# A change to a kernel

A Trainium2 kernel in raw Bass. Each change is traced through the code before it is run; then its result is given, and at the end why.

## The inputs

From the reference program:

~~~python
D_MODEL = 1024
BATCH = 1
SEQ = 256
DEPTH = 2
CTX_LEN = 256
GRID_W = 64
N_MOD = 6
CONV_DIM = 512
CONV_K = 31
MLA_HEADS = 8
Q_LORA = 384
KV_LORA = 256
QK_NOPE = 64
QK_ROPE = 32
V_HEAD = 64
QK_HEAD = QK_NOPE + QK_ROPE
AXIS_PAIRS = QK_ROPE // 4
ROPE_THETA = 10000.0
SOFTMAX_SCALE = 1.0 / math.sqrt(QK_HEAD)
Q_BLOCK = 128
GMLP_DIM = 512
GMLP_GROUPS = 8
GMLP_GROUP_DIM = GMLP_DIM // GMLP_GROUPS
CHUNK = 128
N_BRANCH = 3
COL_Q = 2 * CONV_DIM
COL_KV = COL_Q + Q_LORA
COL_KR = COL_KV + KV_LORA
COL_GM = COL_KR + QK_ROPE
COL_GATE = COL_GM + 2 * GMLP_DIM
IN_DIM = COL_GATE + N_BRANCH * D_MODEL
D_FF = 2816
N_EXPERTS = 8
TOP_K = 2
D_FF_EXPERT = 3584
MOE_BLOCK = 128
N_DENSE_LAYERS = (DEPTH + 1) // 2
N_MOE_LAYERS = DEPTH // 2
RMS_EPS = 1e-6
LN_EPS = 1e-5
kernel_name = "hybrid_conv_mla_gmlp_moe_dit"
~~~

The reference program's inputs, by name, type and shape:

~~~text
x: float32 [1, 256, 1024]
c: float32 [1, 1024]
ctx: float32 [1, 256, 1024]
c_ctx: float32 [1024]
w_mod: float32 [2, 1024, 6144]
b_mod: float32 [2, 6144]
norm_g: float32 [2, 4, 1024]
w_in: float32 [2, 1024, 5792]
b_gate: float32 [2, 3072]
conv_dw: float32 [2, 31, 512]
conv_db: float32 [2, 512]
conv_ln_g: float32 [2, 512]
conv_ln_b: float32 [2, 512]
w_conv_out: float32 [2, 512, 1024]
q_norm_g: float32 [2, 384]
w_uq: float32 [2, 384, 768]
kv_norm_g: float32 [2, 256]
w_ukv: float32 [2, 256, 1024]
w_attn_out: float32 [2, 512, 1024]
gmlp_ln_g: float32 [2, 512]
gmlp_ln_b: float32 [2, 512]
w_spatial: float32 [2, 8, 128, 128]
b_spatial: float32 [2, 8, 128]
w_gmlp_out: float32 [2, 512, 1024]
w_out: float32 [2, 1024, 1024]
ffn_w13: float32 [1, 1024, 5632]
ffn_w2: float32 [1, 2816, 1024]
router_w: float32 [1, 1024, 8]
moe_w13: float32 [1, 8, 1024, 7168]
moe_w2: float32 [1, 8, 3584, 1024]
~~~

## The kernel

This version passes the check below. Parts that the changes do not touch are left out, as marked.

~~~python
from contextlib import ExitStack
import numpy as np
import concourse.bass as bass
from concourse import mybir
F32 = mybir.dt.float32
F32R = mybir.dt.float32r
I32 = mybir.dt.int32
U32 = mybir.dt.uint32
ACT = mybir.ActivationFunctionType
ALU = mybir.AluOpType
AX = mybir.AxisListType
P = 128
D = 1024
KD = D // P
LAT = 256
TOK = 512
LAYERS = 2
HEADS = 8
QK_HEAD = 96
NOPE = 64
VH = 64
# ... lines 22 to 26 left out
FF_TILES = FF // P
FF_GROUPS = (8, 8, 6)
EXPERTS = 8
FFE = 3584
SLOTS = 128
# ... lines 32 to 39 stand in the diff
LN_EPS = 1e-5
PARAMS = (("b_mod", 48), ("norm_g", 32), ("b_gate", 24), ("conv_dw", 4 * TAPS), ("conv_db", 4),
          ("conv_ln_g", 4), ("conv_ln_b", 4), ("q_norm_g", 3), ("kv_norm_g", 2), ("gmlp_ln_g", 4),
          ("gmlp_ln_b", 4))
PCOL = {}
# ... lines 45 to 49 left out
HN = FFE // NB
KQ = HN // P
STEPS = []
for _q in range(1, NB + 1):
    STEPS += [("a", _q, 0), ("turn", _q - 1, 0)]
    if _q == 1:
        STEPS.append(("scatter", 0, 0))
# ... lines 57 to 72 left out
ESPLIT = 6
# ... lines 74 to 76 left out
VECS = 6
MOD_START = 2 * KD
MOD_A = 3
MOD_B = 8
MODS = [(L, g, k) for L in range(LAYERS) for g in range(VECS) for k in range(KD)]
MOD_COL = 256
# ... lines 83 to 102 stand in the diff
        for s in ("gv", "gu"):
            for i in range(4):
                chunks.append((s, L, i))
                accs.append((s, L, i))
        for f in range(8):
            for key, fed in [(("gate", L, f, b), [("gate", L, f, b)]) for b in range(3)] + [
                    (("br", L, f), [("br", L, f, 0), ("br", L, f, 1)]), (("brg", L, f), [("br", L, f, 2)])]:
                chunks.append(key)
                accs += fed
        for f in range(8):
            chunks.append(("out", L, f))
            accs.append(("out", L, f))
        if L == 0:
            k0 = 0
            for g, n in enumerate(FF_GROUPS):
                for k in range(k0, k0 + n):
                    for s in ("fa", "fg"):
# ... lines 120 to 129 left out
CHUNK, ACC, PART = plan()
# ... lines 131 to 137 left out
    def next(self, s, k=1):
        self.n[s] = self.n.get(s, 0) + k
        return self.n[s]
def build(nc, A, out):
    with ExitStack() as ctx:
# ... lines 143 to 155 left out
        rope = place("rope", [P, LAT], F32)
# ... lines 157 to 160 left out
        rstd = place("rstd", [P, TOK], F32)
# ... lines 162 to 181 left out
        ah = place("ah", [P, KD, TOK], F32R)
        al = place("al", [P, KD, TOK], F32R)
# ... lines 184 to 193 left out
        cnh = place("cnh", [P, 5, TOK], F32R)
        cnl = place("cnl", [P, 5, TOK], F32R)
# ... lines 196 to 204 left out
        c32 = place("c32", [P, 5, TOK], F32, w1)
        sq5 = place("sq5", [P, 5, TOK], F32, w1 + 10240)
        csig = place("csig", [P, 2, TOK], F32, w1 + 20480)
        krt = place("krt", [P, 2, TOK], F32, w1 + 24576)
        kT = place("kT", [QK_HEAD, HEADS, TOK], F32, w1)
        V = place("V", [P, 4, HEADS * VH], F32, w1 + 16384)
# ... lines 211 to 277 left out
        before = place("before", [P, 17], F32)
# ... lines 279 to 300 left out
        const_landed = sem("const_landed")
# ... lines 302 to 308 left out
        chunk_used = sem("chunk_used")
        part = sem("part")
# ... lines 311 to 330 left out
        norm_t = sem("norm_t")
        x_hi = sem("x_hi")
        x_lo = sem("x_lo")
        sub_ready = sem("sub_ready")
        sig_ready = sem("sig_ready")
# ... lines 336 to 384 left out
        def p_(L, name, i=0, n=1):
            c = PCOL[name] + i
            return par[L][:, c:c + n]
# ... lines 388 to 411 left out
        def taken(eng, key):
            a = ACC[key]
            eng.wait_ge(acc_free[a % 2], a // 2 + 1)
        n_const = 2
        block = ctx.enter_context(nc.Block())
        @block.sync
        def _(sp):
# ... lines 419 to 433 left out
            for c in range(total):
                for i in range(3):
                    if c == CHUNK[("out", 1, 2 * i + 2)]:
                        sp.wait_ge(chunk_used, CHUNK[("gate", 1, 7, 2)] + 1)
# ... lines 438 to 441 left out
                if c == RAW - 1:
                    sp.dma_start(ident[:], A["ident"]).then_inc(const_landed, 16)
                    sp.dma_start(rope[:], A["rope"]).then_inc(const_landed, 16)
# ... lines 445 to 450 left out
            sp.wait_ge(chunk_used, total)
            sp.dma_start(iota[:], A["iota"]).then_inc(const_landed, 16)
            sp.dma_start(rc[:], A["rc"]).then_inc(const_landed, 16)
            sp.dma_start(rw[:], A["rw"]).then_inc(const_landed, 16)
# ... lines 455 to 474 left out
            for half in range(2):
                sp.wait_ge(fin_ready, KD // 2 * (half + 1))
                ks = slice(KD // 2 * half, KD // 2 * (half + 1))
                sp.dma_start(out[:, ks, :], hres[:, ks, 0:LAT]).then_inc(out_landed, 16)
            sp.wait_ge(out_landed, 32)
        @block.gpsimd
        def _(pool):
# ... lines 482 to 484 left out
            pool.wait_ge(chunk_used, CHUNK[("brg", 0, 7)] + 1)
            for i in range(VECS * KD):
                if i == MOD_B - 1:
                    pool.wait_ge(chunk_used, CHUNK[("out", 0, 0)] + 1)
# ... lines 489 to 491 left out
            pool.wait_ge(chunk_used, len(CHUNK))
# ... lines 493 to 496 left out
        def _(pe):
            n = Counts()
            def mm3(dst, wh, wl, xh, xl, first, last):
                pe.matmul(dst, wh, xh, start=first, stop=False, skip_group_check=True)
                pe.matmul(dst, wh, xl, start=False, stop=False, skip_group_check=True)
                return pe.matmul(dst, wl, xh, start=False, stop=last, skip_group_check=True)
            def weights(key):
                c = CHUNK[key]
                pe.wait_ge(w_lo, c + 1)
                return whi[c % SPLIT], wlo[c % SPLIT]
            def bank(key):
                a = ACC[key]
                if a >= 2:
                    pe.wait_ge(acc_free[a % 2], a // 2)
                return acc_bank[a % 2]
            def column_tile(key, xh, xl, nk, ntok, off=0, acc=None, wait_x=None, signal=chunk_used):
                wh, wl = weights(key)
                b = bank(acc or key)
                for k in range(nk):
                    if wait_x is not None:
                        pe.wait_ge(x_lo, wait_x[k])
                    cols = slice(off + k * P, off + (k + 1) * P)
# ... lines 519 to 532 stand in the diff
                if n.n.get(sumsq_psum):
                    pe.wait_ge(std_ready, n.n[sumsq_psum])
            def add_squares(x, ntok, first, last):
                w = ntok // 4
                for j in range(4):
# ... lines 538 to 540 left out
            def spread_roots(ntok):
                w = ntok // 4
                pe.wait_ge(rs_ready, n.next(rs_ready))
                for j in range(4):
                    mm = pe.matmul(RB[:, j * w:(j + 1) * w], sel8[:, 2 * j:2 * j + 1].broadcast_to([P, P]),
                                   rstd[:, 0:w], start=True, stop=True, skip_group_check=True)
                mm.then_inc(rb_psum, 1)
            def sum_squares(nk, src, ntok, quarters=False):
                stat_bank()
                if quarters:
                    for k in range(nk):
                        pe.wait_ge(sq_ready, n.next(sq_ready))
                        mm = add_squares(src(k), ntok, k == 0, k == nk - 1)
                    mm.then_inc(sumsq_psum, 1)
                    n.next(sumsq_psum)
                    return
                for k in range(nk):
                    pe.wait_ge(sq_ready, n.next(sq_ready))
                    mm = pe.matmul(STAT[:, 0:ntok], ones[:], src(k), start=(k == 0), stop=(k == nk - 1))
                mm.then_inc(sumsq_psum, 1)
                n.next(sumsq_psum)
# ... lines 562 to 590 left out
            xl_seen = 0
            for L in range(LAYERS):
# ... lines 593 to 604 left out
                else:
# ... lines 606 to 614 left out
                            mm.then_inc(sumsq_psum, 1)
                        mod_chunk()
                    n.next(sumsq_psum)
                    spread_roots(TOK)
                    turn_rows(2 * VECS - 2)
# ... lines 620 to 637 stand in the diff
                    for k in range(2):
# ... lines 639 to 654 stand in the diff
                    for hh_ in range(2):
                        b = bank(("uq", L, j, hh_))
                        for k in range(3):
                            cols = slice((k * 2 + hh_) * P, (k * 2 + hh_ + 1) * P)
                            mm = mm3(b[:, 0:nq], wh[:, cols], wl[:, cols], cnh[:, 2 + k, 0:nq],
                                     cnl[:, 2 + k, 0:nq], k == 0, k == 2)
                        mm.then_inc(chunk_used if hh_ else part, 1)
# ... lines 662 to 668 stand in the diff
                        pe.wait_ge(exp_ready, base_u + u - 1)
                    lo, hi = keys_of(t)
                    pe.matmul(sc_bank[u % 2][:, 0:hi - lo], qT_of(j)[:, h, t * P:(t + 1) * P],
                              kT[:, 2 * j + h, lo:hi], start=True, stop=True).then_inc(sc_ready, 1)
                def turn(u):
# ... lines 674 to 676 left out
                        pe.wait_ge(pt_ready, base_u + u)
                    for i in range((hi - lo) // P):
                        mm = pe.transpose(TB[:, i * P:(i + 1) * P], pr[:, u % 2, i * P:(i + 1) * P], ident[:])
                    mm.then_inc(pt_psum, 1)
                def values(u):
# ... lines 682 to 687 stand in the diff
                    for i in range(nk):
                        mm = pe.matmul(o_bank[u % 2][:, 0:VH], pT[:, u % 2, i * P:(i + 1) * P],
                                       V[:, lo // P + i, (2 * j + h) * VH:(2 * j + h + 1) * VH],
                                       start=(i == 0), stop=(i == nk - 1))
                    mm.then_inc(o_psum, 1)
                def outputs(j):
                    pe.wait_ge(o_ready, base_u + (j + 1) * pair_units(L))
                    b = bank(("ot", L, j))
                    for t in range(nq // P):
# ... lines 697 to 708 stand in the diff
                        turn(s - 2)
                    if output_pair(L, s) is not None:
                        outputs(output_pair(L, s))
                    if 3 <= s <= len(units) + 2:
                        values(s - 3)
                    if s and query_pair(L, s) is not None:
                        queries(query_pair(L, s))
# ... lines 716 to 719 left out
                for i in range(4):
                    column_tile(("gv", L, i), ah, al, KD, nq)
                for i in range(4):
                    column_tile(("gu", L, i), ah, al, KD, nq)
# ... lines 724 to 758 left out
                for f in range(8):
# ... lines 760 to 763 left out
                    if f == 0:
                        pe.wait_ge(x_lo, xl_seen)
# ... lines 766 to 768 left out
                xw = [xl_seen + k + 1 for k in range(KD)]
                xl_seen += KD
                for f in range(8):
                    column_tile(("out", L, f), mh, ml, KD, nq, wait_x=xw if f == 0 else None)
# ... lines 773 to 796 left out
                else:
                    spread_roots(nq)
                    sum_squares(KD, lambda k: t16[:, k, 0:nq], nq, quarters=True)
                    spread_roots(nq)
                if L == 0:
                    xw = [xl_seen + k + 1 for k in range(KD)]
                    xl_seen += KD
                    k0 = 0
# ... lines 805 to 811 stand in the diff
                            if k < 2 * KD:
                                mod_chunk()
                            if k in (KD + 2, 2 * KD + 2):
                                turn_rows(VECS + 1 + k // KD)
                        xw2 = [xl_seen + i + 1 for i in range(ng)]
                        xl_seen += ng
                        for f in range(8):
                            column_tile(("f2", g, f), hh, hl, ng, TOK, wait_x=xw2 if f == 0 else None)
# ... lines 820 to 828 left out
            pe.wait_ge(const_landed, 16 * (n_const + 3))
# ... lines 830 to 864 left out
            def product13(which, it, c, count):
                if count is not None:
                    pe.wait_ge((silu_done, h_done)[which], count)
                for k in range(KD):
                    if k % 4 == 0:
                        pe.wait_ge(e_lo, it * EN + (c + k // 4 + 1))
                    wh, wl = ehi[(c + k // 4) % ESPLIT], elo[(c + k // 4) % ESPLIT]
                    cols = slice(k % 4 * HN, (k % 4 + 1) * HN)
# ... lines 873 to 889 left out
            def scatter(it, last):
                pe.wait_ge(y_lo, it * 2 + 1)
                for m in (3,) if last else range(3):
# ... lines 893 to 896 left out
                    cols = slice(half * 512, half * 512 + 512)
# ... lines 898 to 900 left out
            def iteration(it, steps):
                c = EPRE
                for kind, q, half in steps:
# ... lines 904 to 916 left out
                    elif kind == "w2":
# ... lines 918 to 922 left out
                        wh, wl = ehi[c % ESPLIT], elo[c % ESPLIT]
                        for k in range(KQ):
                            cols = slice(k * 512, (k + 1) * 512)
# ... lines 926 to 948 left out
        def _(act):
            n = Counts()
            hi_done = [0]
            def round_to(c_last):
                while hi_done[0] <= min(c_last, len(CHUNK) - 1):
                    c = hi_done[0]
                    act.wait_ge(raw_landed[c % RAW], 16 * (c // RAW + 1))
                    if c >= SPLIT:
                        act.wait_ge(chunk_used, c - SPLIT + 1)
                    nc.scalar.copy(whi[c % SPLIT][:], raw[c % RAW][:]).then_inc(w_hi, 1)
                    hi_done[0] += 1
            def chain(ins):
                ins.then_inc(act_chain, 1)
                act.wait_ge(act_chain, n.next(act_chain))
            def await_acc(key, chunk=None):
                round_to(CHUNK[chunk or key] + 2)
                act.wait_ge(chunk_used, CHUNK[chunk or key] + 1)
                return acc_bank[ACC[key] % 2], acc_free[ACC[key] % 2]
            def await_part(key, chunk):
                round_to(CHUNK[chunk] + 1)
                act.wait_ge(part, PART[key] + 1)
                return acc_bank[ACC[key] % 2], acc_free[ACC[key] % 2]
# ... lines 971 to 975 left out
            def root(ntok, inv_n, which):
                act.wait_ge(sumsq_psum, n.next(sumsq_psum))
                nc.scalar.activation(std[:, 0:ntok], STAT[:, 0:ntok], ACT.Sqrt, bias=eps[:, which:which + 1],
                                     scale=inv_n).then_inc(std_ready, 1)
            def affine_hi(which, ntok, dst, chunks_at=()):
                for k in range(KD):
                    if k in chunks_at:
                        round_to(hi_done[0])
                    for lo, hi, s in streams(ntok):
                        act.wait_ge(norm_t, n.next(norm_t))
# ... lines 986 to 992 left out
            def round_e(it, c):
# ... lines 994 to 996 left out
                nc.scalar.copy(ehi[c % ESPLIT][:], eraw[c % ERAW][:]).then_inc(e_hi, 1)
            def copy_rows(v):
# ... lines 999 to 1001 left out
                nc.scalar.copy(modrow[v % 2][:], mod_bank(v)).then_inc(mod_rows, 1)
# ... lines 1003 to 1005 left out
            for L in range(LAYERS):
                nq = live(L)
                if L == 0:
# ... lines 1009 to 1014 left out
                    round_to(0)
                    affine_hi(0, TOK, ah, (1, 6))
                else:
                    pre_squares(True)
                    root_quarters(TOK)
                    copy_rows(2 * VECS - 2)
                    copy_rows(2 * VECS - 1)
                    affine_hi(0, TOK, ah)
                def low_rank(t, name, ntok):
                    b, free = await_acc((name, L))
# ... lines 1025 to 1030 stand in the diff
                nc.scalar.copy(krt[64:96, 0, LAT:TOK], b[64:96, LAT:TOK]).then_inc(sig_ready, 1)
                for t in range(3):
                    low_rank(2 + t, f"q{t}", nq)
                def low_norm(tiles, ntok, g_name):
# ... lines 1035 to 1065 stand in the diff
                    act.wait_ge(const_landed, 16 * n_const)
                def take_queries(j):
                    for hh_ in range(2):
                        key = ("uq", L, j, hh_)
                        b, free = (await_acc if hh_ else await_part)(key, ("uq", L, j))
# ... lines 1071 to 1081 stand in the diff
                        act.wait_ge(pt_psum, base_u + u + 1)
                        if base_u + u >= 2:
                            act.wait_ge(o_psum, base_u + u - 1)
                        nc.scalar.copy(pT[:, u % 2, 0:hi - lo], TB[:, 0:hi - lo]).then_inc(pt_ready, 1)
                    if s < len(units):
# ... lines 1087 to 1103 left out
                    if out_j is not None:
                        b = acc_bank[ACC[("ot", L, out_j)] % 2]
                        nc.scalar.copy(oh[:, out_j, 0:nq], b[:, 0:nq]).then_inc(x_hi, 1)
                    if s and query_pair(L, s) is not None:
                        take_queries(query_pair(L, s))
                for i in range(4):
                    b, free = await_acc(("gv", L, i))
                    nc.scalar.activation(vT[:, i, 0:nq], b[:, 0:nq], ACT.Gelu_apprx_tanh).then_inc(free, 1)
                for i in range(4):
                    b, free = await_acc(("gu", L, i))
                    nc.scalar.activation(uT[:, i, 0:nq], b[:, 0:nq], ACT.Gelu_apprx_tanh).then_inc(free, 1)
# ... lines 1115 to 1120 left out
                    if i == 2:
                        for k in range(4):
                            act.wait_ge(norm_t, n.next(norm_t))
                            nc.scalar.activation(vT[:, k, 0:nq], vT[:, k, 0:nq], ACT.Identity,
                                                 bias=p_(L, "gmlp_ln_b", k),
                                                 scale=p_(L, "gmlp_ln_g", k)).then_inc(vt_ready, 1)
                round_to(CHUNK[("gu", L, 3)] + 2)
                for c in range(nq // P):
                    act.wait_ge(vt_psum, n.next(vt_psum))
                    nc.scalar.copy(vtok[:, c, :], TB[:]).then_inc(vtok_ready, 1)
# ... lines 1131 to 1133 left out
                for i in range(4):
                    act.wait_ge(sp_done, 4 * L + i + 1)
                    nc.scalar.copy(gmh[:, i, 0:nq], uT[:, i, 0:nq]).then_inc(x_hi, 1)
                for f in range(8):
                    for b_ in range(3):
                        b, free = await_acc(("gate", L, f, b_))
                        nc.scalar.activation(gsig[:, b_, 0:nq], b[:, 0:nq], ACT.Sigmoid,
                                             bias=p_(L, "b_gate", 8 * b_ + f)).then_inc(free, 1)
                        if (f, b_) == (0, 0):
                            root(nq, 1.0 / CONV, 1)
                        if (f, b_) == (0, 1):
                            for i in range(4):
                                act.wait_ge(norm_t, n.next(norm_t))
                                nc.scalar.activation(vT[:, i, 0:nq], cacc[:, i, 0:nq], ACT.Silu,
                                                     bias=p_(L, "conv_ln_b", i),
                                                     scale=p_(L, "conv_ln_g", i)).then_inc(vt_ready, 1)
                                act.wait_ge(vt_ready, 8 * L + 4 + i + 1)
                                nc.scalar.copy(uch[:, i, 0:nq], vT[:, i, 0:nq]).then_inc(x_hi, 1)
                    round_to(CHUNK[("brg", L, f)] + 2)
                    act.wait_ge(norm_t, n.next(norm_t))
                    nc.scalar.copy(mh[:, f, 0:nq], msum[:, f % 2, 0:nq]).then_inc(x_hi, 1)
                for f in range(8):
                    b, free = await_acc(("out", L, f))
                    nc.scalar.copy(y16[:, f, 0:nq], b[:, 0:nq]).then_inc(free, 1)
                    act.wait_ge(free, ACC[("out", L, f)] // 2 + 1)
# ... lines 1159 to 1169 left out
                if L == 0:
# ... lines 1171 to 1174 left out
                    for g, ng in enumerate(FF_GROUPS):
                        for i in range(ng):
                            k = k0 + i
                            b, free = await_acc(("fa", k))
                            if k >= 2:
                                taken(act, ("fg", k - 2))
                            nc.scalar.activation(fsil[:, k % 2, :], b[:], ACT.Silu).then_inc(free, 1)
                            round_to(CHUNK[("fg", k)] + 2)
                            taken(act, ("fg", k))
                            nc.scalar.copy(hh[:, i, :], fh[:, k % 2, :]).then_inc(x_hi, 1)
                            if k in (KD, 2 * KD):
                                copy_rows(VECS + 1 + k // KD)
                        for f in range(8):
                            b, free = await_acc(("f2", g, f))
                            if g == 2:
                                act.wait_ge(free, ACC[("f2", g, f)] // 2 + 1)
# ... lines 1191 to 1197 left out
            for k in range(KD):
                act.wait_ge(norm_t, n.next(norm_t))
# ... lines 1200 to 1202 left out
            nc.scalar.copy(lgT[:], MISC[0:8, 0:LAT]).then_inc(lgt_ready, 1)
# ... lines 1204 to 1213 left out
            def copy_slots(k):
                act.wait_ge(st_psum, k)
                nc.scalar.copy(STr[:], MISC[:, 0:2 * P].rearrange("p (t s) -> p t s", t=2)).then_inc(st_ready, 1)
# ... lines 1217 to 1238 left out
            def iteration(it, steps):
                c = EPRE
                for kind, q, half in steps:
                    if (kind, half) == ("scatter", 1):
                        copy_slots(it + 2)
                    elif kind == "turn":
                        act.wait_ge(hT_psum, it * NB + (q + 1))
                        nc.scalar.copy(hTh[:], ps[4][:].rearrange("p (k s) -> p k s", k=KQ)).then_inc(hT_hi, 1)
# ... lines 1247 to 1273 left out
        def _(dve):
# ... lines 1275 to 1277 left out
            def rest_to(c_last):
                while lo_done[0] <= min(c_last, len(CHUNK) - 1):
                    c = lo_done[0]
                    dve.wait_ge(w_hi, c + 1)
                    dve.tensor_tensor(wlo[c % SPLIT][:], raw[c % RAW][:], whi[c % SPLIT][:].bitcast(F32),
                                      ALU.subtract).then_inc(w_lo, 1)
                    lo_done[0] += 1
            def chain(ins):
                ins.then_inc(dve_chain, 1)
                dve.wait_ge(dve_chain, n.next(dve_chain))
            def await_acc(key, chunk=None):
                rest_to(CHUNK[chunk or key] + 2)
                dve.wait_ge(chunk_used, CHUNK[chunk or key] + 1)
                return acc_bank[ACC[key] % 2], acc_free[ACC[key] % 2]
            def await_part(key, chunk):
                rest_to(CHUNK[chunk] + 1)
                dve.wait_ge(part, PART[key] + 1)
                return acc_bank[ACC[key] % 2], acc_free[ACC[key] % 2]
            def invert(ntok):
                dve.wait_ge(std_ready, n.next(std_ready))
                chain(dve.reciprocal(rstd[:, 0:ntok], std[:, 0:ntok]))
            def invert_quarters(ntok):
                dve.wait_ge(std_ready, n.next(std_ready))
                dve.reciprocal(rstd[:, 0:ntok // 4], std[:, 0:ntok // 4]).then_inc(rs_ready, 1)
                dve.wait_ge(rb_psum, n.next(rb_psum))
            def lo_of(dst, x, hi_part):
                dve.wait_ge(x_hi, n.next(x_hi))
                dve.tensor_tensor(dst, x, hi_part.bitcast(F32), ALU.subtract).then_inc(x_lo, 1)
            def modulated(which, ntok, dst_h, dst_l, chunks_at=()):
                sts = streams(ntok)
                for k in range(KD + 1):
                    if k in chunks_at:
                        rest_to(lo_done[0])
                    if k < KD:
                        for lo, hi, s in sts:
                            dve.scalar_tensor_tensor(t16[:, k, lo:hi], hres[:, k, lo:hi],
                                                     modc[:, 2 * which, s, k:k + 1], RB[:, lo:hi],
                                                     ALU.mult, ALU.mult).then_inc(norm_t, 1)
                    if k and dst_l is not None:
                        for i, (lo, hi, s) in enumerate(sts):
# ... lines 1318 to 1322 left out
                            if i == len(sts) - 1:
                                ins.then_inc(x_lo, 1)
# ... lines 1325 to 1334 left out
            def taps(count):
                for _ in range(count):
                    if not taps_left:
                        return
                    L, i, t = min(taps_left[:2], key=lambda x: (x[2], x[1]))
                    taps_left.remove([L, i, t])
                    if t + 1 < TAPS:
                        taps_left.insert(0, [L, i, t + 1])
                    ns = live(L) // LAT
                    src = up[:, i, 0:ns, t:t + LAT]
                    acc = cacc[:, i, 0:ns * LAT].rearrange("p (s t) -> p s t", s=ns)
                    w = p_(L, "conv_dw", TAPS * i + t)
                    if t == 0:
                        ins = dve.tensor_scalar(acc, src, w, p_(L, "conv_db", i), ALU.mult, ALU.add)
                    else:
                        dve.wait_ge(tap_done[i], (TAPS - 1) * L + t)
                        ins = dve.scalar_tensor_tensor(acc, src, w, acc, ALU.mult, ALU.add)
                    ins.then_inc(tap_done[i] if t < TAPS - 1 else conv_sum, 1)
            def modulation(L, lo, hi):
                dve.wait_ge(modcol_done, VECS * L + hi // 8)
                cols = column_bank(VECS * L + lo // 8)[:, MOD_COL:MOD_COL + 96].rearrange("p (m s) -> p s m", s=2)
# ... lines 1356 to 1360 left out
                for s in range(2):
                    for w in range(2):
                        scale, gate = slice(24 * w + 8, 24 * w + 16), slice(24 * w + 16, 24 * w + 24)
                        if lo <= scale.start < hi:
                            chain(dve.scalar_tensor_tensor(modc[:, 2 * w, s, :], modT[:, s, scale], 1.0,
                                                           p_(L, "norm_g", 16 * w, 8), ALU.add, ALU.mult))
                        if lo <= gate.start < hi:
                            chain(dve.tensor_tensor(modc[:, 2 * w + 1, s, :], modT[:, s, gate],
                                                    p_(L, "norm_g", 16 * w + 8, 8), ALU.mult))
# ... lines 1370 to 1372 left out
            for L in range(LAYERS):
# ... lines 1374 to 1377 left out
                    modulation(0, 0, 16)
                    dve.wait_ge(xt_landed, 16)
                modulated(0, TOK, ah, al, (1, 2, 8) if L == 0 else ())
                if L:
# ... lines 1382 to 1409 stand in the diff
                    dve.tensor_tensor(up[:, i, 0:ns, PAD:PAD + LAT],
                                      b[:, 0:nq].rearrange("p (s t) -> p s t", s=ns),
                                      csig[:, i % 2, 0:nq].rearrange("p (s t) -> p s t", s=ns),
# ... lines 1413 to 1425 stand in the diff
                    for hh_ in range(2):
                        key = ("uq", L, j, hh_)
                        b, free = (await_acc if hh_ else await_part)(key, ("uq", L, j))
                        dve.wait_ge(sig_ready, n.next(sig_ready))
                        chain(dve.tensor_tensor(rstd[64:96, 0:LAT], b[96:128, 0:LAT], rope[96:128, :], ALU.mult))
                        chain(dve.tensor_tensor(rstd[64:96, LAT:TOK], b[64:96, 0:LAT], rope[64:96, :], ALU.mult))
# ... lines 1432 to 1440 stand in the diff
                        dve.wait_ge(sc_ready, base_u + s + 1)
                        chain(dve.tensor_reduce(rowmax[:, i:i + 1], sc_bank[i][:, 0:hi - lo], AX.X, ALU.max))
                        dve.tensor_scalar(negmax[:, i:i + 1], rowmax[:, i:i + 1], -SCALE, None,
                                          ALU.mult).then_inc(negmax_ready, 1)
# ... lines 1445 to 1450 left out
                    taps(TAPS_UNIT[L])
# ... lines 1452 to 1464 left out
                def centre(x):
                    chain(dve.tensor_scalar(rstd[:, 0:nq], STAT[:, 0:nq], 1.0 / CONV, None, ALU.mult))
                    for i in range(4):
                        dve.tensor_tensor(x[:, i, 0:nq], x[:, i, 0:nq], rstd[:, 0:nq], ALU.subtract).then_inc(sub_ready, 1)
# ... lines 1469 to 1476 left out
                for i in range(4):
                    dve.tensor_tensor(vT[:, i, 0:nq], vT[:, i, 0:nq], rstd[:, 0:nq], ALU.mult).then_inc(norm_t, 1)
# ... lines 1479 to 1485 left out
                for i in range(4):
# ... lines 1487 to 1492 left out
                    dve.tensor_tensor(uT[:, i, 0:nq], uT[:, i, 0:nq], msum[:, i % 2, 0:nq], ALU.mult).then_inc(sp_done, 1)
# ... lines 1494 to 1497 left out
                for i in range(4):
                    dve.tensor_tensor(cacc[:, i, 0:nq], cacc[:, i, 0:nq], rstd[:, 0:nq], ALU.mult).then_inc(norm_t, 1)
# ... lines 1500 to 1502 left out
                for f in range(8):
# ... lines 1504 to 1506 left out
                    for b_ in range(3):
                        key = ("br", L, f, b_)
                        b, free = (await_part(key, ("br", L, f)) if b_ == 0 else
                                   await_acc(key, (("br", L, f) if b_ == 1 else ("brg", L, f))))
                        if b_ == 0:
                            for gb in range(3):
                                taken(dve, ("gate", L, f, gb))
                            dve.tensor_tensor(m0, b[:, 0:nq], gsig[:, 0, 0:nq], ALU.mult).then_inc(free, 1)
                        else:
                            dve.tensor_tensor(gsig[:, b_, 0:nq], b[:, 0:nq], gsig[:, b_, 0:nq],
                                              ALU.mult).then_inc(free, 1)
                        dve.wait_ge(free, ACC[key] // 2 + 1)
                    chain(dve.tensor_tensor(m0, m0, gsig[:, 1, 0:nq], ALU.add))
                    dve.tensor_tensor(m0, m0, gsig[:, 2, 0:nq], ALU.add).then_inc(norm_t, 1)
# ... lines 1521 to 1526 left out
                if L == 0:
# ... lines 1528 to 1530 left out
                    for g, ng in enumerate(FF_GROUPS):
                        for i in range(ng):
                            k = k0 + i
                            rest_to(CHUNK[("fa", k)] + 2)
                            b, free = await_acc(("fg", k))
                            taken(dve, ("fa", k))
                            dve.tensor_tensor(fh[:, k % 2, :], b[:], fsil[:, k % 2, :], ALU.mult).then_inc(free, 1)
                            taken(dve, ("fg", k))
                            lo_of(hl[:, i, :], fh[:, k % 2, :], hh[:, i, :])
                        for f in range(8):
                            b, free = await_acc(("f2", g, f))
                            if g == 0:
                                dve.tensor_copy(y16[:, f, :], b[:]).then_inc(free, 1)
                            else:
                                dve.tensor_tensor(y16[:, f, :], b[:], y16[:, f, :], ALU.add).then_inc(free, 1)
# ... lines 1546 to 1551 left out
            dve.wait_ge(const_landed, 16 * (n_const + 3))
# ... lines 1553 to 1562 left out
            def hidden(it, c, q):
                dve.wait_ge(e_used, it * EN + (c + 2))
                dve.wait_ge(silu_done, it * NB + (q + 1))
                dve.tensor_tensor(hq[:], acc_bank[1][:], sact[:], ALU.mult).then_inc(h_done, 1)
# ... lines 1567 to 1580 left out
            dve.tensor_tensor(mask[:], oh1[:], oh2[:], ALU.add).then_inc(mask_ready, 1)
# ... lines 1582 to 1639 left out
            def add_rows(it, last):
                for m in (3,) if last else range(3):
                    t, cols = m % 2, slice(m // 2 * 512, m // 2 * 512 + 512)
# ... lines 1643 to 1648 left out
            def iteration(it, steps):
                c = EPRE
                for kind, q, half in steps:
# ... lines 1652 to 1660 left out
                    elif kind == "w2":
                        rest_next(it, c + ESPLIT, steps)
                        if q == NB - 1:
                            dve.wait_ge(y_hi, it * 2 + (half + 1))
                            cols = slice(half * 512, half * 512 + 512)
# ... lines 1666 to 1692 left out
COL_KR = COL_KV + 256
# ... lines 1694 to 1696 left out
def tiles(w):
# ... lines 1698 to 1702 left out
def dense_chunk(a, key):
    kind, L = key[0], key[1]
# ... lines 1705 to 1708 left out
    if kind == "kr":
        kr = w_in[L, :, COL_KR:COL_KR + 32]
# ... lines 1711 to 1716 left out
        return tiles((w[:, :, :NOPE] if kind == "uk" else w[:, :, NOPE:]).reshape(256, 512))
# ... lines 1718 to 1788 left out
~~~

## The check

Each version is built for the chip and then run in the instruction-level simulator with its race detector on. The run must end, and the outputs must be finite and agree with the reference within bounds. A version can fail by a data race, a semaphore race, a deadlock, NaN or inf, wrong values, a read of memory that it has not written, or a refusal by the build. The simulator fills memory that was never written with NaN and refuses most reads of bytes that still belong to an earlier tile.

## Change 1, to the kernel above

~~~diff
--- before.py
+++ after.py
@@ -32,8 +32,10 @@
 CH = 1024
 RAW = 4
 SPLIT = 3
-TAPS_CA = (5, 5, 5, 5)
-TAPS_UNIT = (2, 3)
+TAPS_IN = {"ca0": (2, 1), "cg1": (4, 2), "ca1": (3, 1), "kv0": (5, 6), "kv1": (5, 6), "kr": (3, 4), "q0": (5, 3),
+           "q1": (5, 3), "q2": (5, 3), "cg2": (3, 2), "ca2": (2, 1), "cg3": (2, 1), "ca3": (3, 1), "uk": (5, 5),
+           "uv": (3, 4)}
+TAPS_UNIT = (1, 3)
 TAPS_GV = 5
 SCALE = QK_HEAD ** -0.5
 RMS_EPS = 1e-6
@@ -83,20 +85,18 @@
 def plan():
     chunks, accs = [], []
     for L in range(LAYERS):
-        for t in ("kv0", "kv1", "kr", "q0", "q1", "q2"):
-            chunks.append((t, L))
-            accs.append((t, L))
-        for i in range(4):
-            for s in ("cg", "ca"):
-                chunks.append((s, L, i))
-                accs.append((s, L, i))
+        for t in (("cg", L, 0), ("ca", L, 0), ("cg", L, 1), ("ca", L, 1), ("kv0", L), ("kv1", L), ("kr", L),
+                  ("q0", L), ("q1", L), ("q2", L), ("cg", L, 2), ("ca", L, 2), ("cg", L, 3), ("ca", L, 3)):
+            chunks.append(t)
+            accs.append(t)
         chunks.append(("uk", L))
         accs += [("uk", L, j) for j in range(4)]
-        chunks.append(("uv", L))
-        accs += [("uv", L, t) for t in range(4)]
         for j in range(4):
             chunks.append(("uq", L, j))
             accs += [("uq", L, j, h) for h in range(2)]
+            if j == 0:
+                chunks.append(("uv", L))
+                accs += [("uv", L, t) for t in range(4)]
             if j > L:
                 accs.append(("ot", L, j - 1 - L))
         accs += [("ot", L, j) for j in range(3 - L, 4)]
@@ -519,14 +519,15 @@
                     mm = mm3(b[:, 0:ntok], wh[:, cols], wl[:, cols], xh[:, k, 0:ntok], xl[:, k, 0:ntok],
                              k == 0, k == nk - 1)
                 mm.then_inc(signal, 1)
-            def column_pair(keys, xh, xl, wait_x):
+            def column_pair(keys, xh, xl, wait_x, ntok):
                 ws = [weights(key) for key in keys]
                 bs = [bank(key) for key in keys]
                 for k in range(KD):
                     pe.wait_ge(x_lo, wait_x[k])
                     cols = slice(k * P, (k + 1) * P)
                     for (wh, wl), b in zip(ws, bs):
-                        mm = mm3(b[:], wh[:, cols], wl[:, cols], xh[:, k, :], xl[:, k, :], k == 0, k == KD - 1)
+                        mm = mm3(b[:, 0:ntok], wh[:, cols], wl[:, cols], xh[:, k, 0:ntok], xl[:, k, 0:ntok],
+                                 k == 0, k == KD - 1)
                         if k == KD - 1:
                             mm.then_inc(chunk_used, 1)
             def stat_bank():
@@ -620,18 +621,21 @@
                     turn_rows(2 * VECS - 1)
                 xw = [xl_seen + k + 1 for k in range(KD)]
                 xl_seen += KD
-                column_pair((("kv0", L), ("kv1", L)), ah, al, xw)
-                column_tile(("kr", L), ah, al, KD, TOK)
+                column_pair((("cg", L, 0), ("ca", L, 0)), ah, al, xw, nq)
+                column_tile(("cg", L, 1), ah, al, KD, nq)
+                column_tile(("ca", L, 1), ah, al, KD, nq)
+                for t in ("kv0", "kv1", "kr"):
+                    column_tile((t, L), ah, al, KD, TOK)
                 for t in ("q0", "q1", "q2"):
                     column_tile((t, L), ah, al, KD, nq)
-                for i in range(4):
-                    column_tile(("cg", L, i), ah, al, KD, nq)
-                    column_tile(("ca", L, i), ah, al, KD, nq)
-                    if i == 0:
-                        sum_squares(2, lambda k: sq5[:, k, :], TOK)
-                    if i == 1:
-                        sum_squares(3, lambda k: sq5[:, 2 + k, 0:nq], nq)
-                pe.wait_ge(x_lo, xl_seen + 2)
+                column_tile(("cg", L, 2), ah, al, KD, nq)
+                sum_squares(2, lambda k: sq5[:, k, :], TOK)
+                column_tile(("ca", L, 2), ah, al, KD, nq)
+                sum_squares(3, lambda k: sq5[:, 2 + k, 0:nq], nq)
+                column_tile(("cg", L, 3), ah, al, KD, nq)
+                column_tile(("ca", L, 3), ah, al, KD, nq)
+                xl_seen += 5
+                pe.wait_ge(x_lo, xl_seen)
                 wh, wl = weights(("uk", L))
                 for j in range(4):
                     b = bank(("uk", L, j))
@@ -639,16 +643,6 @@
                         cols = slice(k * 512 + j * P, k * 512 + (j + 1) * P)
                         mm = mm3(b[:], wh[:, cols], wl[:, cols], cnh[:, k, :], cnl[:, k, :], k == 0, k == 1)
                     mm.then_inc(chunk_used if j == 3 else part, 1)
-                wh, wl = weights(("uv", L))
-                for t in range(4):
-                    b = bank(("uv", L, t))
-                    ts = slice(t * P, (t + 1) * P)
-                    for k in range(2):
-                        mm = mm3(b[:], cnh[:, k, ts], cnl[:, k, ts], wh[:, k * 512:(k + 1) * 512],
-                                 wl[:, k * 512:(k + 1) * 512], k == 0, k == 1)
-                    mm.then_inc(chunk_used if t == 3 else part, 1)
-                xl_seen += 5
-                pe.wait_ge(x_lo, xl_seen)
                 units = UNITS[L]
                 def queries(j):
                     wh, wl = weights(("uq", L, j))
@@ -662,7 +656,7 @@
                 def scores(u):
                     j, h, t = units[u]
                     if (h, t) == (0, 0):
-                        taken(pe, ("uv", L, 3))
+                        taken(pe, ("uk", L, 3))
                         taken(pe, ("uq", L, j, 0))
                         taken(pe, ("uq", L, j, 1))
                     if base_u + u >= 2:
@@ -682,6 +676,8 @@
                     j, h, t = units[u]
                     lo, hi = keys_of(t)
                     nk = (hi - lo) // P
+                    if u == 0:
+                        taken(pe, ("uv", L, 3))
                     pe.wait_ge(pt_ready, base_u + u + 1)
                     if base_u + u >= 2:
                         pe.wait_ge(o_ready, base_u + u - 1)
@@ -697,12 +693,19 @@
                         mm = pe.transpose(b[:, t * P:(t + 1) * P], otok[:, t, :], ident[:])
                     mm.then_inc(ot_psum, 1)
                 base_u = 0 if L == 0 else len(UNITS[0])
+                queries(0)
+                wh, wl = weights(("uv", L))
+                for t in range(4):
+                    b = bank(("uv", L, t))
+                    ts = slice(t * P, (t + 1) * P)
+                    for k in range(2):
+                        mm = mm3(b[:], cnh[:, k, ts], cnl[:, k, ts], wh[:, k * 512:(k + 1) * 512],
+                                 wl[:, k * 512:(k + 1) * 512], k == 0, k == 1)
+                    mm.then_inc(chunk_used if t == 3 else part, 1)
                 stat_bank()
                 if L == 0:
                     pe.wait_ge(const_landed, 16 * n_const)
                 for s in range(len(units) + 4):
-                    if s == 0:
-                        queries(0)
                     if s < len(units):
                         scores(s)
                     if 2 <= s <= len(units) + 1:
@@ -805,7 +808,7 @@
                     for g, ng in enumerate(FF_GROUPS):
                         for k in range(k0, k0 + ng):
                             if k == 0:
-                                column_pair((("fa", 0), ("fg", 0)), ah, al, xw)
+                                column_pair((("fa", 0), ("fg", 0)), ah, al, xw, TOK)
                             else:
                                 column_tile(("fa", k), ah, al, KD, TOK)
                                 column_tile(("fg", k), ah, al, KD, TOK)
@@ -1025,6 +1028,14 @@
                     nc.scalar.copy(c32[:, t, 0:ntok], b[:, 0:ntok]).then_inc(free, 1)
                     act.wait_ge(free, ACC[(name, L)] // 2 + 1)
                     nc.scalar.activation(sq5[:, t, 0:ntok], c32[:, t, 0:ntok], ACT.Square).then_inc(sq_ready, 1)
+                def conv_gate(i):
+                    b, free = await_acc(("cg", L, i))
+                    if i >= 2:
+                        taken(act, ("ca", L, i - 2))
+                    nc.scalar.activation(csig[:, i % 2, 0:nq], b[:, 0:nq], ACT.Sigmoid).then_inc(free, 1)
+                    round_to(CHUNK[("ca", L, i)] + 2)
+                conv_gate(0)
+                conv_gate(1)
                 low_rank(0, "kv0", TOK)
                 low_rank(1, "kv1", TOK)
                 b, free = await_acc(("kr", L))
@@ -1035,31 +1046,22 @@
                     for t in tiles:
                         act.wait_ge(norm_t, n.next(norm_t))
                         nc.scalar.copy(cnh[:, t, 0:ntok], sq5[:, t, 0:ntok]).then_inc(x_hi, 1)
-                for i in range(4):
-                    b, free = await_acc(("cg", L, i))
-                    if i >= 2:
-                        taken(act, ("ca", L, i - 2))
-                    nc.scalar.activation(csig[:, i % 2, 0:nq], b[:, 0:nq], ACT.Sigmoid).then_inc(free, 1)
-                    round_to(CHUNK[("ca", L, i)] + 2)
-                    if i == 1:
-                        root(TOK, 1.0 / 256, 0)
-                        low_norm((0, 1), TOK, "kv_norm_g")
-                    if i == 2:
-                        root(nq, 1.0 / 384, 0)
-                        low_norm((2, 3, 4), nq, "q_norm_g")
+                conv_gate(2)
+                root(TOK, 1.0 / 256, 0)
+                low_norm((0, 1), TOK, "kv_norm_g")
+                round_to(CHUNK[("cg", L, 3)] + 2)
+                root(nq, 1.0 / 384, 0)
+                low_norm((2, 3, 4), nq, "q_norm_g")
+                conv_gate(3)
                 act.wait_ge(x_lo, XLO_0 * L + 13)
-                taken(act, ("ca", L, 3))
+                taken(act, ("kr", L))
+                chain(nc.scalar.copy(kT[64:96, :, :], krt[64:96, 0:1, :].broadcast_to([32, HEADS, TOK])))
+                round_to(CHUNK[("uk", L)] + 1)
                 for j in range(4):
                     key = ("uk", L, j)
                     b, free = await_part(key, ("uk", L)) if j < 3 else await_acc(key, ("uk", L))
                     chain(nc.scalar.copy(kT[0:64, 2 * j, :], b[0:64, :]))
                     nc.scalar.copy(kT[0:64, 2 * j + 1, :], b[64:128, :]).then_inc(free, 1)
-                taken(act, ("kr", L))
-                chain(nc.scalar.copy(kT[64:96, :, :], krt[64:96, 0:1, :].broadcast_to([32, HEADS, TOK])))
-                for t in range(4):
-                    key = ("uv", L, t)
-                    b, free = await_part(key, ("uv", L)) if t < 3 else await_acc(key, ("uv", L))
-                    nc.scalar.copy(V[:, t, :], b[:]).then_inc(free, 1)
                 units = UNITS[L]
                 base_u = 0 if L == 0 else len(UNITS[0])
                 if L == 0:
@@ -1071,11 +1073,15 @@
                         if nq == TOK:
                             nc.scalar.copy(qT_of(j)[64:96, hh_, LAT:TOK], b[64:96, LAT:TOK])
                         nc.scalar.copy(qT_of(j)[0:64, hh_, 0:nq], b[0:64, 0:nq]).then_inc(sig_ready, 1)
+                taken(act, ("ca", L, 3))
+                take_queries(0)
+                for t in range(4):
+                    key = ("uv", L, t)
+                    b, free = await_part(key, ("uv", L)) if t < 3 else await_acc(key, ("uv", L))
+                    nc.scalar.copy(V[:, t, :], b[:]).then_inc(free, 1)
                 for s in range(len(units) + 4):
                     if L == 0 and s >= KD and s % KD == 0 and s <= len(units):
                         copy_rows(1 + s // KD)
-                    if s == 0:
-                        take_queries(0)
                     if 2 <= s <= len(units) + 1:
                         u = s - 2
                         lo, hi = keys_of(units[u][2])
@@ -1382,28 +1388,7 @@
                     modulation(1, 16, 48)
                 chain(dve.memset(up[:, :, :, 0:PAD], 0.0))
                 chain(dve.memset(up[:, :, :, PAD + LAT:], 0.0))
-                for t in ("kv0", "kv1"):
-                    rest_to(CHUNK[(t, L)] + 2)
-                b, free = await_acc(("kr", L))
-                if L == 0:
-                    dve.wait_ge(const_landed, 16 * n_const)
-                dve.wait_ge(sig_ready, n.next(sig_ready))
-                chain(dve.tensor_tensor(krt[64:96, 1, 0:LAT], b[96:128, 0:LAT], rope[96:128, :], ALU.mult))
-                chain(dve.tensor_tensor(krt[64:96, 0, 0:LAT], b[64:96, 0:LAT], rope[64:96, :], ALU.mult))
-                dve.tensor_tensor(krt[64:96, 0, 0:LAT], krt[64:96, 0, 0:LAT], krt[64:96, 1, 0:LAT],
-                                  ALU.add).then_inc(free, 1)
-                for t in range(3):
-                    rest_to(CHUNK[(f"q{t}", L)] + 2)
-                def low_norm(tiles, ntok, name):
-                    invert(ntok)
-                    for i, t in enumerate(tiles):
-                        dve.scalar_tensor_tensor(sq5[:, t, 0:ntok], c32[:, t, 0:ntok], p_(L, name, i),
-                                                 rstd[:, 0:ntok], ALU.mult, ALU.mult).then_inc(norm_t, 1)
-                    dve.wait_ge(norm_t, n.next(norm_t, len(tiles)))
-                    for i, t in enumerate(tiles):
-                        lo_of(cnl[:, t, 0:ntok], sq5[:, t, 0:ntok], cnh[:, t, 0:ntok])
-                for i in range(4):
-                    rest_to(CHUNK[("cg", L, i)] + 2)
+                def conv_input(i):
                     b, free = await_acc(("ca", L, i))
                     taken(dve, ("cg", L, i))
                     ns = nq // LAT
@@ -1413,13 +1398,45 @@
                                       ALU.mult).then_inc(free, 1)
                     taken(dve, ("ca", L, i))
                     taps_left.append([L, i, 0])
-                    taps(TAPS_CA[i])
-                    if i == 1:
-                        low_norm((0, 1), TOK, "kv_norm_g")
-                    if i == 2:
-                        low_norm((2, 3, 4), nq, "q_norm_g")
-                rest_to(CHUNK[("uk", L)] + 2)
-                rest_to(CHUNK[("uv", L)] + 2)
+                    taps(TAPS_IN[f"ca{i}"][L])
+                def low_norm(tiles, ntok, name):
+                    invert(ntok)
+                    for i, t in enumerate(tiles):
+                        dve.scalar_tensor_tensor(sq5[:, t, 0:ntok], c32[:, t, 0:ntok], p_(L, name, i),
+                                                 rstd[:, 0:ntok], ALU.mult, ALU.mult).then_inc(norm_t, 1)
+                    dve.wait_ge(norm_t, n.next(norm_t, len(tiles)))
+                    for i, t in enumerate(tiles):
+                        lo_of(cnl[:, t, 0:ntok], sq5[:, t, 0:ntok], cnh[:, t, 0:ntok])
+                rest_to(CHUNK[("cg", L, 0)] + 2)
+                conv_input(0)
+                rest_to(CHUNK[("cg", L, 1)] + 2)
+                taps(TAPS_IN["cg1"][L])
+                conv_input(1)
+                for t in ("kv0", "kv1"):
+                    rest_to(CHUNK[(t, L)] + 2)
+                    taps(TAPS_IN[t][L])
+                b, free = await_acc(("kr", L))
+                if L == 0:
+                    dve.wait_ge(const_landed, 16 * n_const)
+                dve.wait_ge(sig_ready, n.next(sig_ready))
+                chain(dve.tensor_tensor(krt[64:96, 1, 0:LAT], b[96:128, 0:LAT], rope[96:128, :], ALU.mult))
+                chain(dve.tensor_tensor(krt[64:96, 0, 0:LAT], b[64:96, 0:LAT], rope[64:96, :], ALU.mult))
+                dve.tensor_tensor(krt[64:96, 0, 0:LAT], krt[64:96, 0, 0:LAT], krt[64:96, 1, 0:LAT],
+                                  ALU.add).then_inc(free, 1)
+                taps(TAPS_IN["kr"][L])
+                for t in ("q0", "q1", "q2"):
+                    rest_to(CHUNK[(t, L)] + 2)
+                    taps(TAPS_IN[t][L])
+                rest_to(CHUNK[("cg", L, 2)] + 2)
+                taps(TAPS_IN["cg2"][L])
+                low_norm((0, 1), TOK, "kv_norm_g")
+                conv_input(2)
+                rest_to(CHUNK[("cg", L, 3)] + 2)
+                low_norm((2, 3, 4), nq, "q_norm_g")
+                taps(TAPS_IN["cg3"][L])
+                conv_input(3)
+                rest_to(CHUNK[("uk", L)] + 1)
+                taps(TAPS_IN["uk"][L])
                 units = UNITS[L]
                 base_u = 0 if L == 0 else len(UNITS[0])
                 def turn_queries(j):
@@ -1432,9 +1449,10 @@
                         dve.tensor_tensor(qT_of(j)[64:96, hh_, 0:LAT], rstd[64:96, 0:LAT], rstd[64:96, LAT:TOK],
                                           ALU.add).then_inc(free, 1)
                         taken(dve, key)
+                turn_queries(0)
+                rest_to(CHUNK[("uv", L)] + 2)
+                taps(TAPS_IN["uv"][L])
                 for s in range(len(units) + 4):
-                    if s == 0:
-                        turn_queries(0)
                     if s < len(units):
                         lo, hi = keys_of(units[s][2])
                         i = s % 2
~~~

### Trace

1. Hunks in order.
- `TAPS_CA` becomes `TAPS_IN`, per place and layer; `TAPS_UNIT` becomes (1, 3).
- `plan()`: chunk and accumulator order is now cg0, ca0, cg1, ca1, kv0, kv1, kr, q0, q1, q2, cg2, ca2, cg3, ca3, uk, uq0, uv, uq1 and so on.
- `column_pair` takes `ntok`; it now serves cg0/ca0, and the fa/fg call passes `TOK`.
- PE: column tiles reordered, both `sum_squares` calls moved, one `x_lo` wait for all five low-rank tiles, queries(0) before uv, scores wait on `("uk", L, 3)`, values(0) waits on `("uv", L, 3)`.
- ACT: `conv_gate`, krt copy before uk, query pair 0 before the V copies.
- DVE: `conv_input`, low norms and taps interleaved, turn_queries(0) before the loop.

2. Numbers for layer 0, chunk/accumulator: cg0 0/0, ca0 1/1, cg1 2/2, ca1 3/3, kv0 4/4, kv1 5/5, kr 6/6, q0–q2 7–9, cg2 10, ca2 11, cg3 12, ca3 13, uk 14 (accs 14–17), uq0 15 (18, 19), uv 16 (20–23), uq1 17 (24, 25). PE issues exactly this order, so `chunk_used` and `bank(key)` agree with the plan. The parts are issued uk0–2, uq0h0, uv0–2. How `PART` is numbered is in left-out lines; `accs` has the same order.

3. Does the first pair start? ACT's `round_to(0)` and `affine_hi(..., (1, 6))` round chunks 0, 1, 2; DVE's `(1, 2, 8)` gives their low parts. The pair needs w_lo 2 and has it. Two weights are held out of `SPLIT = 3`, and chunk 3 waits for chunk_used 1. In layer 1, the await on f2 tile 7 has already rounded two chunks ahead on both engines, which are cg0 and ca0. The pair starts in both layers.

4. Does the conv head block?
- ACT conv_gate(0) waits chunk_used 1, writes csig[0], frees acc 0 and rounds chunk 3.
- DVE conv_input(0) calls `rest_to(3)` (w_hi 4), waits chunk_used 2 and `taken(dve, ("cg", L, 0))`, then frees acc 1.
- PE cg1 needs acc_free[0] ≥ 1 and ca1 needs acc_free[1] ≥ 1; both come.
- conv_gate(1) rounds 4 (chunk_used 2) and 5 (chunk_used 3); DVE follows to 5.
- kv0 needs acc_free[0] ≥ 2 (cg1), kv1 needs acc_free[1] ≥ 2 (ca1).

Each wait is fed by an instruction issued earlier.

5. Middle trip: kr, q, cg2. DVE does `rest_to` 6, 7, 8 and 9–11; ACT rounds the same chunks in the low_rank and kr awaits. q1 needs acc_free[0] ≥ 4, which DVE's kr add gives. conv_gate(2) rounds 12 and 13, the latter needing chunk_used 11, which is cg2 itself. Raw slots: chunk 13 replaces chunk 9, already subtracted by `rest_to` at q2. No cycle.

6. Could the two roots and the low norms lock each other? PE issues cg2, sums for kv, ca2, sums for q. ACT's first root needs only the first sum. DVE has done `rest_to(12)`, then `invert` waits on std_ready; its scaled tiles raise norm_t, ACT's copies raise x_hi, DVE subtracts. Then ACT's `round_to(CHUNK[("cg", L, 3)] + 2)` rounds 14, needing chunk_used 12 (ca2). PE ca2 needs w_lo 12 and acc 9 freed by q2's copy: both done. PE's second sum waits std_ready from root one. DVE conv_input(2) needs cg2 freed and ca2 used, then `rest_to(14)`, rounded by ACT before root two. All proceed.

7. Is `std` overwritten while DVE inverts it? ACT's root two follows `act.wait_ge(norm_t, ...)` of low norm one, whose tiles follow the chained reciprocal. Closed. `rstd` is rewritten only after the `x_hi` waits of `lo_of`, and ACT's copies raise x_hi only after `act.wait_ge(norm_t, ...)` for the scaled tiles that read `rstd`; conv_input and taps do not touch it.

8. Tail: conv_gate(3) waits chunk_used 13; cg3 needs acc 10 freed, ca3 needs acc 11 freed by conv_input(2). It rounds 15; conv_input(3) calls `rest_to(15)`. PE waits x_lo = 8 + 5 = 13, which ACT's `XLO_0 * L + 13` also names. For uk, ACT frees each part; the last await rounds 16 (chunk_used 14). queries(0) finds chunk 15 split. turn_queries(0) needs w_hi 17, then 18; ACT gives 17 at uk3 and 18 in take_queries' second half. PE uv needs w_lo 17, done in DVE's first await_part, and acc 18 freed by DVE. uv3 rounds 18 with chunk_used 16 present. DVE's `rest_to(18)` waits on ACT alone, and no uv step waits on DVE after accs 18 and 19. No deadlock.

9. Overlaid bytes from w1: c32 0–10240, sq5 10240–20480, csig 20480–24576, krt 24576–28672; kT 0–16384, V 16384–24576. Can kT hit live data now that the ca3 wait comes later? kT covers c32 and sq5 tiles 0–2 only. Their last readers are the DVE subtractions counted by x_lo 13; the square sums precede the roots. csig lies outside kT.

10. V covers sq5 tiles 3 and 4 and all of csig. `taken(act, ("ca", L, 3))` stands before take_queries(0) and the V loop; that free is raised by the multiply that reads csig[1], and the csig[0] reader was already acknowledged by `taken(dve, ("ca", L, i))`. The V writes are therefore ordered after the reads.

11. Does conv_gate(2) overwrite csig[0] too soon? `taken(act, ("ca", L, i - 2))` orders it; conv_gate(3) likewise with ca1.

12. Scores dropped the uv wait. kT's writers are ACT copies: the krt copy and the even heads are chained, and uk3's free follows. `taken(pe, ("uk", L, 3))` covers all of them. krt's live halves are covered by `taken(act, ("kr", L))`, since DVE waited on sig_ready before its final add. V's first reader is values(0), which waits `("uv", L, 3)`; ACT is strict FIFO, and PE's uv2/uv3 bank waits acknowledge uv0/uv1.

13. acc_free increments alternate between ACT and DVE (17 ACT, 18–19 DVE, 20 ACT). PE fills acc a + 2 only after a is freed, so increments on one semaphore are ordered. PSUM: one engine at a time per accumulator; DVE's query reads wait on sig_ready from ACT's copy.

14. Taps: cacc is now written earlier, right after ca0. Its address and the final flush are in left-out lines. t16 and ah are finished before chunk_used 2, as the pair waited for every x_lo. Counting 124 taps: layer 0 does 55 + 36 × 1 = 91 where 20 + 72 = 92 ran before; a remainder existed before too. Layer 1 does 43 + 60 = 103, below 124; `taps` returns on an empty list. Each tap waits on `tap_done[i]`. Every `TAPS_IN` key used exists.

15. Operands: `column_pair` with nq = 256 in layer 1 reads `xh[:, k, 0:ntok]` and writes `b[:, 0:ntok]`; consumers read 0:nq. kv and kr stay at `TOK`. Legal, and nothing unwritten is read.

16. Weighing: no fault in the printed lines. The riskiest new access is ACT's V copy over csig and sq5, closed by `taken(act, ("ca", L, 3))` and the x_lo wait. The remaining doubt is the unseen `PART` numbering and the placement of cacc and qT. The forecast is a pass.

Verdict before the run: it passes the check (chance of passing: 86 in 100).

### Result

The version passed the check.

## Why change 1 passed

A near version deadlocked:

~~~text
DeadlockException: Deadlock detected!
simulate(): machine quiescent with 13 timeline(s) still parked — deadlock:
  Core 0: DVE waits for ACT, ACT waits for DVE.
  The program has branches, so an instruction said to be still to come may never run.
  Core 0: DVE is stuck at I-13230 (TensorTensor, kernel.py:1287): w_hi (Sem109) is 14 and must be >= 15. ACT I-10504 (TensorCopy, kernel.py:961) would add 1, but comes 4 instructions after I-10497, where ACT is stuck; 205 more instructions would add to it.
[cut]
~~~

From that version to this one:

~~~diff
--- before.py
+++ after.py
@@ -1050,4 +1050,5 @@
                 root(TOK, 1.0 / 256, 0)
                 low_norm((0, 1), TOK, "kv_norm_g")
+                round_to(CHUNK[("cg", L, 3)] + 2)
                 root(nq, 1.0 / 384, 0)
                 low_norm((2, 3, 4), nq, "q_norm_g")
~~~

The weakest place is the second low norm, where ACT and DVE feed each other. On DVE, `rest_to(CHUNK[("cg", L, 3)] + 2)` stands before `low_norm((2, 3, 4), nq, "q_norm_g")`. In layer 0 that is `rest_to(14)`, so DVE needs w_hi ≥ 15 before it can raise norm_t for tiles 2 to 4.

On ACT, `conv_gate(2)` rounds only up to chunk 13, which leaves w_hi at 14. Without the added line, chunk 14 is next rounded inside `conv_gate(3)`, after ACT's own `low_norm((2, 3, 4), ...)`, which waits on norm_t. Each engine then waits for the other.

The near version's message fits: DVE is stuck at I-13230 with "w_hi (Sem109) is 14 and must be >= 15", and I-10504, which would add 1, comes 4 instructions after ACT's stuck I-10497. That I-10497 is the low norm's first norm_t wait is likely; the message does not name its semaphore.

The line `round_to(CHUNK[("cg", L, 3)] + 2)` puts the rounding of chunk 14 before the second root. Its own wait, chunk_used ≥ 12, is met by ca2, which needs w_lo 12 and accumulator 9, both given earlier. The deciding rule comes from the code: each engine issues its waits in program order.

The trace in hindsight. The forecast was right. Step 6 decided it: it found that ACT rounds chunk 14 before the second root, needing chunk_used 12, and that DVE can then pass `rest_to(14)`.

One slip is in step 5: "already subtracted by `rest_to` at q2". Chunk 9 is subtracted by q0's call, since 7 + 2 = 9; q2's call reaches 11. The conclusion stands.

Two sentences are too broad. Step 9 gives the subtractions as the last readers of c32 too, but `lo_of` reads only sq5 and cnh; c32 is last read by the `scalar_tensor_tensor` of `low_norm`, which DVE issues before the subtractions. Step 14 says that each tap waits on `tap_done[i]`, but the tap with `t == 0` does not; it starts the sum and reads no earlier tap. Neither changes the forecast.

Step 3's layer 1 start leans on left-out plan lines, and step 14's loop counts on the left-out `UNITS`. Step 16's doubts about `PART` numbering and the placement of cacc and qT led to no failure in the simulator run; nothing was run on a chip.

To carry over. When a norm exchanged between two engines is moved among weight-splitting calls, compare the highest chunk one engine has rounded before the exchange with the highest chunk the other demands before feeding it.
